# Block mixing S5 scan, window pooling and memory attention, then a feed-forward

A Trainium2 kernel in Tile, and a series of changes to it. Each change is traced through the code, then its result is given.

The kernel walks four query tiles of 512 tokens and sends each through an S5 state-space branch, a windowed-pooling branch and a memory-attention branch, gates them together and applies a feed-forward part. Weights stream in the fixed order of `_SEQ`: `w_emit` loads one block into a `wr` tile, and `split` makes a high part on ScalarE and a low remainder on VectorE or GpSimd, which TensorE combines in three matmuls per product. `wget` emits weights up to `AHEAD` positions in front of the one it returns, into four `wh` and four `wl` slots. Generators in `background` are advanced by `step` between foreground matmul groups, one generator at a time. Tile derives the semaphores from the tile accesses and hands out slots per tag.

## The inputs

The reference program's inputs, by name, type and shape:

~~~text
x_prompt: float32 [1, 2048, 1024]
x_sample: float32 [8, 1, 1024]
mem_prompt: float32 [1, 256, 1024]
cache_mem_k: float32 [1, 8, 256, 4, 128]
cache_mem_v: float32 [1, 8, 256, 4, 128]
state_ssm_re: float32 [1, 8, 32, 64]
state_ssm_im: float32 [1, 8, 32, 64]
state_pool: float32 [1, 8, 15, 512]
g_mix_pre: float32 [1, 1024]
g_mix_post: float32 [1, 1024]
g_ffn_pre: float32 [1, 1024]
g_ffn_post: float32 [1, 1024]
g_mem: float32 [1, 1024]
w_in: float32 [1, 1024, 4608]
w_kv: float32 [1, 1024, 1024]
ssm_lam_re: float32 [1, 32, 64]
ssm_lam_im: float32 [1, 32, 64]
ssm_log_dt: float32 [1, 32]
ssm_b_re: float32 [1, 32, 64, 16]
ssm_b_im: float32 [1, 32, 64, 16]
ssm_c_re: float32 [1, 32, 16, 64]
ssm_c_im: float32 [1, 32, 16, 64]
ssm_d: float32 [1, 512]
ssm_w_glu: float32 [1, 512, 512]
ssm_b_glu: float32 [1, 512]
pool_w: float32 [1, 4, 128, 128]
pool_scale: float32 [1, 512]
w_branch_up: float32 [1, 3, 512, 1024]
w_out: float32 [1, 1024, 1024]
w_ffn_in: float32 [1, 1024, 5632]
w_ffn_out: float32 [1, 2816, 1024]
~~~

## The kernel

This version passes the check below. Parts that the changes do not touch are left out, as marked.

~~~python
import math
from contextlib import ExitStack
import numpy as np
import concourse.bass as bass
import concourse.bacc as bacc
import concourse.tile as tile
from concourse import mybir
from concourse.bass_utils import run_bass_kernel_spmd
from concourse.masks import make_identity
F32 = mybir.dt.float32
F32R = mybir.dt.float32r
I32 = mybir.dt.int32
AF = mybir.ActivationFunctionType
ALU = mybir.AluOpType
AX = mybir.AxisListType.X
MUL, ADD, SUB = ALU.mult, ALU.add, ALU.subtract
P = 128
SEQ = 2048
DM = 1024
KD = DM // P
TQ = 512
NQ = SEQ // TQ
NCK = TQ // 4
NS = 8
QS = 1
BW = 512
NB = BW // P
DFF = 2816
NF = DFF // P
FCH = (6, 6, 5, 5)
FOFF = (0, 6, 12, 17)
NMEM = 256
NH = 4
W520 = TQ + NS
EPS = 1e-6
SCALE = P ** -0.5
GELU_K = 2.0 * math.sqrt(2.0 / math.pi)
MAGIC = 1.5 * 2.0 ** 23
TC_ARGS = {"schedule_with_timeline_sim": True}
AHEAD = 4
STEPS = (2, 3, 1, 1)
ON_POOL = ("us", "gl", "uq", "wk", "wv")
ORDER = ((1, 2, 0), (0, 1, 2), (0, 1, 2), (0, 1, 2))
def _weight_plan():
    us = [("us", i) for i in range(4)]
    glu = [("gl", i) for i in range(2)]
    proj = [("uq", 0), ("uq", 1), ("KT",), ("V",), ("uq", 2), ("uq", 3)]
    proj += [("up", 3), ("up", 2), ("up", 1), ("pw",), ("up", 0)]
    def gates(b):
        r = []
        for j in range(KD):
            if j % 2 == 0:
                r.append(("ub", b, j // 2))
            r.append(("gt", b, j))
        return r
    wo = [("wo", m) for m in range(KD)]
    ffn = []
    for c in range(len(FCH)):
        for f in range(FOFF[c], FOFF[c] + FCH[c]):
            ffn += [("fa", f), ("fb", f)]
        if c > 0:
            ffn += [("fo", c - 1, m) for m in range(KD)]
    ffn += [("fo", len(FCH) - 1, m) for m in range(KD)]
    seq = [("wk", h) for h in range(NH)] + [("wv", i) for i in range(4)] + us
    for q in range(NQ):
        if q > 0:
            seq += glu
        seq += proj
        for b in ORDER[q]:
            if q == 0 and b == 0:
                seq += glu
            seq += gates(b)
        seq += wo
        if q + 1 < NQ:
            seq += us
        seq += ffn
    return seq
_SEQ = _weight_plan()
_STORED = [k for k in dict.fromkeys(_SEQ) if k[0] not in ("KT", "V")]
_WIDX = {k: i for i, k in enumerate(_STORED)}
def _ncols(key):
    if key[0] == "pw":
        return NB * P
    if key[0] == "fo":
        return FCH[key[1]] * P
    return KD * P
def trunk(ctx, tc, nc, I, O):
    V, S, G, T = nc.vector, nc.scalar, nc.gpsimd, nc.tensor
    pool = ctx.enter_context(tc.tile_pool(name="sb", bufs=1))
    psp = ctx.enter_context(tc.tile_pool(name="ps", bufs=1, space=bass.MemoryType.PSUM))
    drp = ctx.enter_context(tc.tile_pool(name="dr", bufs=1, space=bass.MemoryType.DRAM))
    uid = [0]
    BUFS = {"h": 16, "br": 24, "acc": 8, "xr": 3, "U": 7, "G": 2, "PT": 4, "tmp": 7, "rb": 1, "rb2": 1,
            "ops": 4, "wr": 2, "wh": 4, "wl": 4}
    SIZE = {"tmp": 528, "ops": 512, "G": 512, "wr": 1024, "wh": 1024, "wl": 1024}
    def nm(tag):
        uid[0] += 1
        return f"{tag}_{uid[0]}"
    def slot(tag, dt=F32):
        n = nm(tag)
        return pool.tile([P, SIZE.get(tag, W520)], dt, tag=tag, name=n, bufs=BUFS[tag])
    def small(shape, tag, bufs=1, dt=F32):
        n = nm(tag)
        return pool.tile(shape, dt, tag=tag, name=n, bufs=bufs)
    def psum():
        n = nm("pa")
        return psp.tile([P, 512], F32, tag="pa", name=n, bufs=6)
    def psum2():
        n = nm("pb")
        return psp.tile([P, 512], F32, tag="pb", name=n, bufs=2)
    def dram(shape, name):
        return drp.tile(shape, F32, tag=name, name=name, bufs=1)
    def f(ap):
        return ap.bitcast(F32)
    def split(dst_hi, dst_lo, src, eng=None):
        S.activation(dst_hi, src, AF.Copy)
        (eng or V).tensor_tensor(dst_lo, src, f(dst_hi), SUB)
    def blocks(q):
        return [(0, 256), (256, 264)] if q == QS else [(0, 512)]
    def width(q):
        return W520 if q == QS else TQ
    ident = small([P, P], "ident")
    make_identity(nc, ident)
# ... lines 124 to 140 left out
    d_ops = dram([4, 7, P, 512], "d_ops")
    d_x2 = dram([NQ, KD, P, W520], "d_x2")
    d_qs = dram([NH * NS, P], "d_qs")
    d_ps = dram([NH * NS, NMEM], "d_ps")
    d_rb = dram([NQ, P, W520], "d_rb")
    background = []
    def step(n=1):
        while n > 0 and background:
            try:
                next(background[0])
                n -= 1
            except StopIteration:
                background.pop(0)
    def flush():
        step(1 << 30)
    seq = _SEQ
    wstate = {"emit": 0, "cur": 0, "buf": {}}
    def w_emit(i):
        key = seq[i]
        n = _ncols(key)
        raw = slot("wr")
        if key[0] == "KT":
            src = d_kt
        elif key[0] == "V":
            src = d_v
        else:
            src = I["w_all"][_WIDX[key]]
        nc.sync.dma_start(raw[:, :n], src[:, :n])
        hi, lo = slot("wh", F32R), slot("wl", F32R)
        split(hi[:, :n], lo[:, :n], raw[:, :n], G if key[0] in ON_POOL else V)
        wstate["buf"][i] = (hi, lo)
    def wget(*key):
        i = wstate["cur"]
        assert seq[i] == key, (seq[i], key)
        while wstate["emit"] <= min(i + AHEAD, len(seq) - 1):
            w_emit(wstate["emit"])
            wstate["emit"] += 1
        wstate["cur"] += 1
        return wstate["buf"].pop(i)
    def mm3(out, wh, wl, rh, rl, start, stop):
        T.matmul(out, lhsT=wh, rhs=rh, start=start, stop=False)
        T.matmul(out, lhsT=wh, rhs=rl, start=False, stop=False)
        T.matmul(out, lhsT=wl, rhs=rh, start=False, stop=stop)
    def mmk(q, ps, w, act, off=0, first=True, last=True):
        hi, lo = w
        nk = len(act)
        bl = blocks(q)
        for k in range(nk):
            sl = slice(off + k * P, off + (k + 1) * P)
            st, sp = first and k == 0, last and k == nk - 1
            ah, al = act[k]
            for p_, (o, n) in zip(ps, bl):
                T.matmul(p_[:, :n], lhsT=hi[:, sl], rhs=ah[:, o:o + n], start=st, stop=False)
                T.matmul(p_[:, :n], lhsT=hi[:, sl], rhs=al[:, o:o + n], start=False, stop=False)
            for p_, (o, n) in zip(ps, bl):
                T.matmul(p_[:, :n], lhsT=lo[:, sl], rhs=ah[:, o:o + n], start=False, stop=sp)
    def pst(q):
        return [psum() for _ in blocks(q)]
    def each(q, ps):
        return [(p_[:, :n], slice(o, o + n)) for p_, (o, n) in zip(ps, blocks(q))]
    def rsqrt_core(d, v, n):
        a = slot("tmp")[:, :n]
        V.tensor_scalar(d.bitcast(I32), v.bitcast(I32), -0.5, float(0x5F3759DF), MUL, ADD)
        V.tensor_scalar(v, v, -0.5, None, MUL)
        for _ in range(3):
            V.tensor_tensor(a, d, d, MUL)
            V.tensor_tensor(a, a, v, MUL)
            V.scalar_tensor_tensor(d, a, 1.5, d, ADD, MUL)
    def rsqrt_mean(dst, sums, bl):
        for o, n in bl:
            ps = psum2()
            T.matmul(ps[:, :n], lhsT=ones, rhs=sums[:, o:o + n], start=True, stop=True)
            v = slot("tmp")[:, :n]
            V.tensor_scalar(v, ps[:, :n], 1.0 / DM, EPS, MUL, ADD)
            rsqrt_core(dst[:, o:o + n], v, n)
    def rsqrt_scaled(dst, sums, r, bl):
        for o, n in bl:
            ps = psum2()
            T.matmul(ps[:, :n], lhsT=ones, rhs=sums[:, o:o + n], start=True, stop=True)
            v = slot("tmp")[:, :n]
            d = dst[:, o:o + n]
            rr = r[:, o:o + n]
            V.tensor_tensor(v, rr, ps[:, :n], MUL)
            V.tensor_tensor(v, v, rr, MUL)
            V.tensor_scalar(v, v, 1.0 / DM, EPS, MUL, ADD)
            rsqrt_core(d, v, n)
            V.tensor_tensor(d, d, rr, MUL)
    def load_x(q, k):
        t = slot("xr")
        nc.sync.dma_start(t[:, :TQ], I["x_t"][q, :, k, :])
        if q == QS:
            nc.sync.dma_start(t[:, TQ:], I["xs_t"][:, k, :])
        return t
    def diagonal(rb, nt):
        d = small([P, 4], "diag", 2)
        for i in range(nt):
            t = slot("tmp")[:, :P]
            V.tensor_tensor(t, rb[:, i * P:(i + 1) * P], ident, MUL)
            V.tensor_reduce(d[:, i:i + 1], t, AX, ADD)
        return d
    def norm_first(h):
        st = slot("tmp")
        for k in range(KD):
            xt = slot("br")[:, :TQ]
            nc.sync.dma_start(xt, I["x_t"][0, :, k, :])
            hi, lo = slot("h", F32R), slot("h", F32R)
            gk = g_pre[:, k:k + 1]
            S.activation(hi[:, :TQ], xt, AF.Copy, scale=gk)
            V.scalar_tensor_tensor(lo[:, :TQ], xt, gk, f(hi[:, :TQ]), MUL, SUB)
            h.append((hi, lo))
            sq = st if k == 0 else slot("tmp")
            S.activation(sq[:, :TQ], xt, AF.Square)
            if k > 0:
                G.tensor_tensor(st[:, :TQ], st[:, :TQ], sq[:, :TQ], ADD)
        rb = slot("rb2")
        rsqrt_mean(rb, st, [(0, TQ)])
        return rb
    def normed(q, ps):
        if q > 0:
            return each(q, ps)
        t = slot("tmp")
        V.tensor_tensor(t[:, :TQ], rb0[:, :TQ], ps[0], MUL)
        return [(t[:, :TQ], slice(0, TQ))]
    def norm_stats(q):
        n = width(q)
        st = slot("tmp")
        for k in range(KD):
            xt = load_x(q, k)
            if k == 0:
                S.activation(st[:, :n], xt[:, :n], AF.Square)
            else:
                sq = slot("tmp")
                S.activation(sq[:, :n], xt[:, :n], AF.Square)
                G.tensor_tensor(st[:, :n], st[:, :n], sq[:, :n], ADD)
            if k % 2:
                yield
        rb = slot("rb")
        rsqrt_mean(rb, st, blocks(q))
        nc.sync.dma_start(d_rb[q, :, :n], rb[:, :n])
        yield
    def norm_apply(q, h):
        n = width(q)
        rb = slot("rb")
        nc.sync.dma_start(rb[:, :n], d_rb[q, :, :n])
        for k in range(KD):
            xt = load_x(q, k)
            t = slot("tmp")
            V.scalar_tensor_tensor(t[:, :n], xt[:, :n], g_pre[:, k:k + 1], rb[:, :n], MUL, MUL)
            hi, lo = slot("h", F32R), slot("h", F32R)
            split(hi[:, :n], lo[:, :n], t[:, :n])
            h.append((hi, lo))
            yield
    def mem_kv():
        mt = [slot("br") for _ in range(4)]
        for i in range(4):
            nc.sync.dma_start(mt[i][:, :512], I["mem_t"][:, i, :])
        st, sq = slot("tmp"), slot("tmp")
        S.activation(st[:, :512], mt[0][:, :512], AF.Square)
        for i in range(1, 4):
            sq = slot("tmp")
            S.activation(sq[:, :512], mt[i][:, :512], AF.Square)
            V.tensor_tensor(st[:, :512], st[:, :512], sq[:, :512], ADD)
        V.tensor_tensor(st[:, :256], st[:, :256], st[:, 256:512], ADD)
        mh, ml = [], []
        for i in range(4):
            hi, lo = slot("br", F32R), slot("br", F32R)
            for j in range(2):
                sl = slice(j * NMEM, (j + 1) * NMEM)
                gk = g_mem[:, 2 * i + j:2 * i + j + 1]
                S.activation(hi[:, sl], mt[i][:, sl], AF.Copy, scale=gk)
                V.scalar_tensor_tensor(lo[:, sl], mt[i][:, sl], gk, f(hi[:, sl]), MUL, SUB)
                mh.append(hi[:, sl])
                ml.append(lo[:, sl])
        rb = slot("rb")
        rsqrt_mean(rb, st, [(0, NMEM)])
        rv = diagonal(rb, 2)
        for hh in range(NH):
            wh, wl = wget("wk", hh)
# ... lines 319 to 337 left out
        for m in range(2):
# ... lines 339 to 341 left out
            nc.sync.dma_start(O["mv"][:, m, :], t[:, :BW])
    def exp_precise(dst, src, n):
        k, r, p = (slot("tmp")[:, :n] for _ in range(3))
        V.tensor_scalar(k, src, 1.0 / math.log(2.0), MAGIC, MUL, ADD)
        V.tensor_scalar(k, k, -MAGIC, None, ADD)
        V.tensor_scalar(k, k, -126.0, 127.0, ALU.max, ALU.min)
        V.scalar_tensor_tensor(r, k, -0.693359375, src, MUL, ADD)
        V.scalar_tensor_tensor(r, k, 2.12194440e-4, r, MUL, ADD)
        V.tensor_scalar(p, r, 1.0 / 5040.0, None, MUL)
        for c in (1.0 / 720, 1.0 / 120, 1.0 / 24, 1.0 / 6, 0.5, 1.0):
            V.scalar_tensor_tensor(p, p, c, r, ADD, MUL)
        V.tensor_scalar(k.bitcast(I32), k, float(2 ** 23), float(127 * 2 ** 23), MUL, ADD)
        V.scalar_tensor_tensor(dst, p, 1.0, k, ADD, MUL)
# ... lines 355 to 380 left out
    def s5_params():
# ... lines 382 to 406 left out
        def cmul(o, x, y):
            V.tensor_tensor(t0, x[0], y[0], MUL)
            V.tensor_tensor(t1, x[1], y[1], MUL)
            V.tensor_tensor(o[0], t0, t1, SUB)
            V.tensor_tensor(t0, x[0], y[1], MUL)
            V.tensor_tensor(t1, x[1], y[0], MUL)
            V.tensor_tensor(o[1], t0, t1, ADD)
# ... lines 414 to 420 left out
        am1 = zr
        V.tensor_scalar(am1, ar, -1.0, None, ADD)
        V.tensor_tensor(t0, am1, lr, MUL)
        V.tensor_tensor(t1, ai, li, MUL)
# ... lines 425 to 431 left out
    def s5_operators(pre):
# ... lines 433 to 437 left out
        def bc(a, g):
            return a[:, 4 * g:4 * g + 4].unsqueeze(2).to_broadcast([P, 4, 16])
        for g in range(4):
# ... lines 441 to 461 left out
                V.tensor_tensor(t1, bbi, bc(a_i, g), MUL)
                V.tensor_tensor(Bv[0][:, :, 3 - k, :], t0, t1, SUB)
                V.tensor_tensor(t0, bbi, bc(a_r, g), MUL)
                V.tensor_tensor(t1, bbr, bc(a_i, g), MUL)
                V.tensor_tensor(Bv[1][:, :, 3 - k, :], t0, t1, ADD)
            yield
            BD = [slot("br"), slot("br")]
            for c in range(2):
                bd = BD[c][:, :512].rearrange("p (r h s c) -> p r h (s c)", r=4, h=2, s=4)
                V.memset(BD[c][:, :512], 0.0)
                bsrc = Bc[c][:, :256].rearrange("p (r x) -> p r x", r=4)
                for h in range(2):
                    sl = slice(64 * h, 64 * h + 64)
                    S.activation(bd[sl, :, h, :], bsrc[sl], AF.Copy)
                ps = psum2()
                for i in range(4):
                    T.transpose(ps[:, i * P:(i + 1) * P], BD[c][:, i * P:(i + 1) * P], ident)
                ev = slot("br")
                S.activation(ev[:, :512], ps, AF.Copy)
                nc.sync.dma_start(d_ops[g, c], ev[:, :512])
            V.tensor_scalar(t1, ci_, -1.0, None, MUL)
            ps = psum2()
            for i in range(4):
                o = ps[:, i * 16:(i + 1) * 16]
                T.matmul(o, lhsT=BD[0][:, i * P:(i + 1) * P], rhs=cr_[:, i, :], start=True, stop=False)
                T.matmul(o, lhsT=BD[1][:, i * P:(i + 1) * P], rhs=t1[:, i, :], start=False, stop=True)
            kt = slot("tmp")
            ktv = kt[:, :64].rearrange("p (r c) -> p r c", r=4)
            dg = kt[:, 64:128].rearrange("p (r c) -> p r c", r=4)
            V.tensor_tensor(dg, dpp[:, 4 * g:4 * g + 4].unsqueeze(2).to_broadcast([P, 4, 16]),
                            eye.unsqueeze(1).to_broadcast([P, 4, 16]), MUL)
            V.tensor_tensor(ktv, dg, ps[:, :64].rearrange("p (r c) -> p r c", r=4), ADD)
            tp = slot("br")
            V.memset(tp[:, :512], 0.0)
            tpv = tp[:, :512].rearrange("p (r t h c) -> p r h t c", r=4, h=2, t=4)
            for h in range(2):
                for t in range(4):
                    n = 16 * (t + 1)
                    src = 64 * h + 16 * (3 - t)
                    nc.sync.dma_start(tpv[64 * h:64 * h + n, :, h, t, :], ktv[src:src + n])
            nc.sync.dma_start(d_ops[g, 2], tp[:, :512])
            yield
            Wc = [slot("tmp"), slot("tmp")]
            Wv = [t[:, :256].rearrange("p (r s c) -> p r s c", r=4, s=4) for t in Wc]
            for t in range(4):
                a_r, a_i = apow[t + 1]
                V.tensor_tensor(t0, cr_, bc(a_r, g), MUL)
                V.tensor_tensor(t1, ci_, bc(a_i, g), MUL)
                V.tensor_tensor(Wv[0][:, :, t, :], t0, t1, SUB)
                V.tensor_tensor(t0, cr_, bc(a_i, g), MUL)
                V.tensor_tensor(t1, ci_, bc(a_r, g), MUL)
                V.tensor_tensor(t0, t0, t1, ADD)
                V.tensor_scalar(Wv[1][:, :, t, :], t0, -1.0, None, MUL)
            for c in range(2):
                wd = slot("br")
                V.memset(wd[:, :512], 0.0)
                wdv = wd[:, :512].rearrange("p (r t h c) -> p r h t c", r=4, h=2, t=4)
                wsrc = Wc[c][:, :256].rearrange("p (r t c) -> p r t c", r=4, t=4)
                for h in range(2):
                    sl = slice(64 * h, 64 * h + 64)
                    S.activation(wdv[sl, :, h], wsrc[sl], AF.Copy)
                nc.sync.dma_start(d_ops[g, 3 + c], wd[:, :512])
            yield
            tc_, ts_ = slot("br"), slot("br")
            u0 = slot("tmp")
# ... lines 527 to 548 left out
    def ssm_project(q, h):
        ps = [psum() for _ in range(4)]
        pss = psum2() if q == QS else None
        for i in range(4):
            wh, wl = wget("us", i)
            for kk in range(2):
# ... lines 555 to 557 left out
                st, sp = k == 0, k == KD - 1
                outs = [(ps[s], slice(s * P, (s + 1) * P)) for s in range(4)]
                if pss is not None:
                    outs.append((pss[:NS, :], slice(TQ, W520)))
                for o, cs_ in outs:
                    T.matmul(o, lhsT=hi[:, cs_], rhs=wh[:, sl], start=st, stop=False)
                    T.matmul(o, lhsT=hi[:, cs_], rhs=wl[:, sl], start=False, stop=False)
                    T.matmul(o, lhsT=lo[:, cs_], rhs=wh[:, sl], start=False, stop=sp)
        U = [slot("U") for _ in range(4)]
        rs = diagonal(rb0, 4) if q == 0 else None
        for s in range(4):
            for g in range(4):
                dst = U[g][:, :512].rearrange("p (x s c) -> p x s c", x=8, s=4)[:, :, s, :]
                src = ps[s][:, g * P:(g + 1) * P].rearrange("p (x c) -> p x c", x=8)
                S.activation(dst, src, AF.Copy, scale=1.0 if rs is None else rs[:, s:s + 1])
        us = None
        if pss is not None:
            us = slot("U")[:NS, :BW]
            S.activation(us, pss[:NS, :], AF.Copy)
        return U, us
    def s5_group(q, g, U, us, out):
        def op(i):
            t = slot("ops")
            nc.sync.dma_start(t, d_ops[g, i])
            return t
# ... lines 583 to 586 left out
        Ut = slot("U")
        S.activation(Ut[:, :512], pu, AF.Copy)
        yield
        e = []
        for B in (Bre, Bim):
            pe = psum2()
            for i in range(4):
                sl = slice(i * P, (i + 1) * P)
                T.matmul(pe[:, sl], lhsT=B[:, sl], rhs=Ut[:, sl], start=True, stop=True)
            e.append(pe)
        if q == QS:
# ... lines 598 to 624 left out
        gs = slice(4 * g, 4 * g + 4)
        for dst, a, b, o, cy in ((gr, t0, t1, SUB, carry[0]), (gi, t2, t3, ADD, carry[1])):
            V.tensor_copy(v3(dst)[:, :, 0], cy[:, gs])
            V.tensor_tensor(v3(dst)[:, :, 1:P], v3(a)[:, :, 0:P - 1], v3(b)[:, :, 0:P - 1], o)
            V.tensor_tensor(cy[:, gs], v3(a)[:, :, P - 1], v3(b)[:, :, P - 1], o)
        Tp, Wre, Wim = op(2), op(3), op(4)
# ... lines 631 to 633 left out
        for i in range(4):
            sl = slice(i * P, (i + 1) * P)
            T.matmul(pyv[:, i], lhsT=Ut[:, sl], rhs=t3d(Tp[:, sl]), start=True, stop=False)
            T.matmul(pyv[:, i], lhsT=gr[:, sl], rhs=t3d(Wre[:, sl]), start=False, stop=False)
            T.matmul(pyv[:, i], lhsT=gi[:, sl], rhs=t3d(Wim[:, sl]), start=False, stop=True)
        yield
        y = slot("tmp")[:, :512]
# ... lines 641 to 647 left out
        yT = slot("U")
        S.activation(yT[:, :TQ], pt, AF.Copy)
        if q == QS:
            V.tensor_copy(yT[:, TQ:W520], ysT)
        out.append(yT)
        yield
    def s5(q, U, us, out):
        for g in range(4):
            yield from s5_group(q, g, U[g], us, out)
    def gelu(dst, src):
        S.activation(dst, src, AF.Square)
        V.tensor_scalar(dst, dst, 0.044715, 1.0, MUL, ADD)
        V.tensor_tensor(dst, dst, src, MUL)
        S.activation(dst, dst, AF.Sigmoid, scale=GELU_K)
        V.tensor_tensor(dst, dst, src, MUL)
    def sample_state(g, us, Bre, Bim):
        ut = []
# ... lines 665 to 677 left out
        pe = psum2()
        for c, B in enumerate((Bre, Bim)):
            for i in range(4):
                o = (c * 4 + i) * NS
                T.matmul(pe[:, o:o + NS], lhsT=B[:, i * P:(i + 1) * P], rhs=ut[1][:, i, :], start=True, stop=True)
        ev = pe[:, :8 * NS].rearrange("p (c r b) -> p c r b", c=2, r=4)
        hn = small([P, 2, 4, NS], "hn", 1)
# ... lines 685 to 697 left out
    def sample_out(g, samp, Tp, Wre, Wim):
        ut, h0 = samp
        py = psum2()
        for i in range(4):
            sl = slice(i * 32, (i + 1) * 32)
            t0 = slice(i * P, i * P + 32)
            T.matmul(py[:NS, sl], lhsT=ut[:, i, :], rhs=Tp[:, t0], start=True, stop=False)
            T.matmul(py[:NS, sl], lhsT=h0[:, 0, i, :], rhs=Wre[:, t0], start=False, stop=False)
            T.matmul(py[:NS, sl], lhsT=h0[:, 1, i, :], rhs=Wim[:, t0], start=False, stop=True)
        ys = small([NS, P], "ys", 1)
        gelu(ys, py[:NS, :P])
        pt = psum2()
        T.transpose(pt[:, :NS], ys, ident[:NS, :NS])
        ysT = small([P, NS], "ysT", 1)
        V.tensor_copy(ysT, pt[:, :NS])
        return ysT
    def glu(q, yT):
        n = width(q)
        act = []
        for m in range(NB):
            hi, lo = slot("br", F32R), slot("br", F32R)
            split(hi[:, :n], lo[:, :n], yT[m][:, :n], G)
            act.append((hi, lo))
        out = []
        for i in range(2):
            w = wget("gl", i)
            for mi in range(2):
                m = 2 * i + mi
                ps = pst(q)
                mmk(q, ps, w, act, off=mi * NB * P)
                t = slot("tmp")
                for p_, sl in each(q, ps):
                    S.activation(t[:, sl], p_, AF.Sigmoid, bias=bglu[:, m:m + 1])
                V.tensor_tensor(t[:, :n], t[:, :n], yT[m][:, :n], MUL)
                hi, lo = slot("br", F32R), slot("br", F32R)
                split(hi[:, :n], lo[:, :n], t[:, :n])
                out.append((hi, lo))
        return out
    def pool_project(q, m, h):
        n = width(q)
        w = wget("up", m)
        ps = pst(q)
        mmk(q, ps, w, h)
        pbt = slot("tmp")
        pb = pbt[:, :528].rearrange("p (s c) -> p s c", s=4)
        for p_, (o, nn) in zip(ps, blocks(q)):
            ns = min(nn, TQ) // P
            s0 = o // P
            src = p_[:, :ns * P].rearrange("p (s c) -> p s c", c=P)
            if q == 0:
                V.tensor_tensor(pb[:, :, 4:132], rb0[:, :TQ].rearrange("p (s c) -> p s c", c=P), src, MUL)
            else:
                S.activation(pb[:, s0:s0 + ns, 4:132], src, AF.Copy)
        V.tensor_copy(pb[:, :, 0:4], hist[:, m])
        V.tensor_copy(hist[:, m], pb[:, :, 128:132])
        win = 2 << m
        A = slot("tmp")[:, :528].rearrange("p (s c) -> p s c", s=4)
        G.tensor_tensor(A[:, 1:4, 0:132], pb[:, 1:4, 0:132], pb[:, 0:3, 0:132], ADD)
        G.tensor_tensor(A[:, 0, 1:132], pb[:, 0, 1:132], pb[:, 3, 0:131], ADD)
        if m >= 1:
            B = slot("tmp")[:, :528].rearrange("p (s c) -> p s c", s=4)
            G.tensor_tensor(B[:, 2:4, 1:132], A[:, 2:4, 1:132], A[:, 0:2, 1:132], ADD)
            G.tensor_tensor(B[:, 0:2, 1:132], A[:, 0:2, 1:132], A[:, 2:4, 0:131], ADD)
            A = B
        if m >= 2:
            B = slot("tmp")[:, :528].rearrange("p (s c) -> p s c", s=4)
            G.tensor_tensor(B[:, :, 2:132], A[:, :, 2:132], A[:, :, 1:131], ADD)
            A = B
        if m >= 3:
            B = slot("tmp")[:, :528].rearrange("p (s c) -> p s c", s=4)
            G.tensor_tensor(B[:, :, 4:132], A[:, :, 4:132], A[:, :, 2:130], ADD)
            A = B
# ... lines 770 to 772 left out
        V.scalar_tensor_tensor(pd[:, :TQ].rearrange("p (s c) -> p s c", s=4), A[:, :, 4:132], 1.0 / win,
                               pb[:, :, 4:132], MUL, SUB)
        if q == QS:
            hs = small([P, NS, 16], "hs", 1)
# ... lines 777 to 782 left out
        hi, lo = slot("br", F32R), slot("br", F32R)
        split(hi[:, :n], lo[:, :n], pd[:, :n])
        return hi, lo
    def pool_mix(q, m, pd, w):
        ps = pst(q)
        mmk(q, ps, w, [pd], off=m * P)
        hi, lo = slot("br", F32R), slot("br", F32R)
        sc = pscale[:, m:m + 1]
        for p_, sl in each(q, ps):
            S.activation(hi[:, sl], p_, AF.Copy, scale=sc)
            V.scalar_tensor_tensor(lo[:, sl], p_, sc, f(hi[:, sl]), MUL, SUB)
        return hi, lo
    def q_project(q, m, h, qs):
        w = wget("uq", m)
        ps = pst(q)
        mmk(q, ps, w, h)
        hi, lo = slot("br", F32R), slot("br", F32R)
        for p_, sl in normed(q, ps):
            e = min(sl.stop, TQ)
            nn = e - sl.start
            S.activation(hi[:, sl.start:e], p_[:, :nn], AF.Copy)
            V.tensor_tensor(lo[:, sl.start:e], p_[:, :nn], f(hi[:, sl.start:e]), SUB)
        if q == QS:
            V.tensor_copy(qs[:, m, :], ps[-1][:, 256:264])
        return hi, lo
    def scores(q, m, qt, KT):
        hi, lo = qt
        ks = slice(m * NMEM, (m + 1) * NMEM)
        es = []
        for half in range(2):
            ps = psum()
            for j in range(2):
                ts_ = slice((2 * half + j) * P, (2 * half + j + 1) * P)
                o = ps[:, j * NMEM:(j + 1) * NMEM]
                T.matmul(o, lhsT=hi[:, ts_], rhs=KT[0][:, ks], start=True, stop=False)
                T.matmul(o, lhsT=hi[:, ts_], rhs=KT[1][:, ks], start=False, stop=False)
                T.matmul(o, lhsT=lo[:, ts_], rhs=KT[0][:, ks], start=False, stop=True)
            mx = small([P, 6], "mx", 2)
            V.tensor_reduce(mx[:, 0:2], ps.rearrange("p (j m) -> p j m", j=2), AX, ALU.max)
            V.tensor_scalar(mx[:, 0:2], mx[:, 0:2], -SCALE, None, MUL)
            e = slot("tmp")
            for j in range(2):
                sl = slice(j * NMEM, (j + 1) * NMEM)
                S.activation(e[:, sl], ps[:, sl], AF.Exp, bias=mx[:, j:j + 1], scale=SCALE, accum_out=mx[:, 2 + j:3 + j])
            V.reciprocal(mx[:, 4:6], mx[:, 2:4])
            for j in range(2):
                sl = slice(j * NMEM, (j + 1) * NMEM)
                S.activation(e[:, sl], e[:, sl], AF.Copy, scale=mx[:, 4 + j:5 + j])
            es.append(e)
        return es
    def attend(q, m, es, Vw):
        pp = [psum2() for _ in range(2)]
        for half in range(2):
            for j in range(2):
                s = 2 * half + j
                for mt in range(2):
                    T.transpose(pp[mt][:, s * P:(s + 1) * P],
                                es[half][:, j * NMEM + mt * P:j * NMEM + (mt + 1) * P], ident)
        pT = [slot("PT", F32R) for _ in range(4)]
        for mt in range(2):
            split(pT[2 * mt][:, :TQ], pT[2 * mt + 1][:, :TQ], pp[mt])
        po = psum()
        for mt in range(2):
            vs = slice(mt * BW + m * P, mt * BW + (m + 1) * P)
            mm3(po, Vw[0][:, vs], Vw[1][:, vs], pT[2 * mt][:, :TQ], pT[2 * mt + 1][:, :TQ], mt == 0, mt == 1)
        oh, ol = slot("br", F32R), slot("br", F32R)
        split(oh[:, :TQ], ol[:, :TQ], po)
        return oh, ol
    def sample_attention(qs, o_mem):
        pt = psum2()
        T.transpose(pt[:NH * NS, :P], qs.rearrange("p h b -> p (h b)"), ident)
        qrow = small([NH * NS, P], "qrow")
        S.activation(qrow, pt[:NH * NS, :P], AF.Copy)
        nc.sync.dma_start(d_qs, qrow)
        sc = small([P, 2, NS, NH], "sc")
        qv = d_qs.rearrange("(h b) d -> b h d", b=NS)
        for b in range(NS):
            qb = slot("U")
            nc.sync.dma_start(qb[:, :512].rearrange("p (h d) -> p h d", h=NH),
                              qv[b].unsqueeze(0).to_broadcast([P, NH, P]))
            for mt in range(2):
                kc = slot("U")
                nc.sync.dma_start(kc[:, :512], I["ck"][b, mt])
                G.tensor_tensor(kc[:, :512], kc[:, :512], qb[:, :512], MUL)
                V.tensor_reduce(sc[:, mt, b, :], kc[:, :512].rearrange("p (h d) -> p h d", h=NH), AX, ADD)
                yield
        pp = psum2()
        for mt in range(2):
            T.transpose(pp[:NH * NS, mt * P:(mt + 1) * P], sc[:, mt].rearrange("p b h -> p (b h)"), ident)
        mx = small([NH * NS, 4], "smx")
        V.tensor_reduce(mx[:, 0:1], pp[:NH * NS, :NMEM], AX, ALU.max)
        V.tensor_scalar(mx[:, 0:1], mx[:, 0:1], -SCALE, None, MUL)
        e = small([NH * NS, NMEM], "se_s")
        S.activation(e, pp[:NH * NS, :NMEM], AF.Exp, bias=mx[:, 0:1], scale=SCALE, accum_out=mx[:, 1:2])
        V.reciprocal(mx[:, 2:3], mx[:, 1:2])
        V.tensor_scalar(e, e, mx[:, 2:3], None, MUL)
        nc.sync.dma_start(d_ps, e)
        yield
        os_ = small([P, NS, NH], "os")
        dv = d_ps.rearrange("(b h) m -> b h m", b=NS)
        for b in range(NS):
            for hp in range(2):
                pb = slot("U")
                nc.sync.dma_start(pb[:, :512].rearrange("p (h m) -> p h m", h=2),
                                  dv[b, 2 * hp:2 * hp + 2].unsqueeze(0).to_broadcast([P, 2, NMEM]))
                vc = slot("U")
                nc.sync.dma_start(vc[:, :512], I["cv_t"][:, b, hp])
                G.tensor_tensor(vc[:, :512], vc[:, :512], pb[:, :512], MUL)
                V.tensor_reduce(os_[:, b, 2 * hp:2 * hp + 2], vc[:, :512].rearrange("p (h m) -> p h m", h=2), AX, ADD)
                yield
        for m in range(NH):
            hi, lo = o_mem[m]
            split(hi[:, TQ:W520], lo[:, TQ:W520], os_[:, :, m])
        yield
    def projections(q, h, br):
        qs = small([P, NH, NS], "qs") if q == QS else None
        o_mem, pd, es, qt = [], {}, {}, []
        ns = 2 if q == 0 else 0
        qt.append(q_project(q, 0, h, qs))
        step(ns)
        qt.append(q_project(q, 1, h, qs))
        KT = wget("KT")
        es[0] = scores(q, 0, qt[0], KT)
        Vw = wget("V")
        step(ns)
        qt.append(q_project(q, 2, h, qs))
        o_mem.append(attend(q, 0, es[0], Vw))
        es[1] = scores(q, 1, qt[1], KT)
        step(ns)
        qt.append(q_project(q, 3, h, qs))
        if q == QS:
            background.append(sample_attention(qs, o_mem))
            step(2)
        o_mem.append(attend(q, 1, es[1], Vw))
        es[2] = scores(q, 2, qt[2], KT)
        step(ns)
        pd[3] = pool_project(q, 3, h)
        o_mem.append(attend(q, 2, es[2], Vw))
        es[3] = scores(q, 3, qt[3], KT)
        step(ns)
        pd[2] = pool_project(q, 2, h)
        o_mem.append(attend(q, 3, es[3], Vw))
        step(ns)
        pd[1] = pool_project(q, 1, h)
        step(ns)
        w = wget("pw")
        pd[0] = pool_project(q, 0, h)
        step(ns)
        o_pool = {}
        for m in (3, 2, 1, 0):
            o_pool[m] = pool_mix(q, m, pd[m], w)
        br[1] = [o_pool[m] for m in range(NB)]
        br[2] = o_mem
    def gates(q, b, first, last, h, ob, acc, out):
        n = width(q)
        wub = None
        for j in range(KD):
            if j % 2 == 0:
# ... lines 941 to 945 left out
            mmk(q, pu, wub, ob, off=(j % 2) * NB * P)
            step(STEPS[q])
            if first:
                acc.append(slot("acc"))
            t = acc[j] if first else slot("tmp")
            for (g_, sl), (u_, _) in zip(normed(q, pg), each(q, pu)):
                S.activation(t[:, sl], g_, AF.Sigmoid)
                V.tensor_tensor(t[:, sl], t[:, sl], u_, MUL)
            if not first:
                (V if last else G).tensor_tensor(acc[j][:, :n], acc[j][:, :n], t[:, :n], ADD)
            if last:
                hi, lo = slot("br", F32R), slot("br", F32R)
                split(hi[:, :n], lo[:, :n], acc[j][:, :n])
# ... lines 959 to 1000 left out
    def ffn_in(q, c, h2, rb2):
# ... lines 1002 to 1021 left out
        return out
    def ffn_out(q, c, ft, z, last):
        n = width(q)
        st = slot("tmp") if last else None
# ... lines 1026 to 1059 left out
    def run(*gens):
        for gen in gens:
            for _ in gen:
                pass
    def s5_first(U, yT):
        pre = s5_params()
        yield
        ops = s5_operators(pre)
        for g in range(4):
            for mark in ops:
                yield
                if mark == "done":
                    break
            yield from s5_group(0, g, U[g], None, yT)
# ... lines 1074 to 1123 left out
_OUTS = {
# ... lines 1125 to 1127 left out
def _pack(a):
# ... lines 1129 to 1131 left out
    def kt(w):
        k = w.shape[0] // P
        return w.reshape(k, P, -1).transpose(1, 0, 2).reshape(P, -1)
# ... lines 1135 to 1189 left out
    d["eye16"] = c(np.tile(np.eye(16, dtype=np.float32), (8, 1)))
# ... lines 1191 to 1196 left out
def kernel(**inputs):
    arrays = _pack({k: np.asarray(v) for k, v in inputs.items()})
    nc = bacc.Bacc("TRN2", target_bir_lowering=False, num_devices=1)
    I = {k: nc.dram_tensor("in_" + k, v.shape, F32, kind="ExternalInput").ap() for k, v in arrays.items()}
    O = {k: nc.dram_tensor("out_" + k, s, F32, kind="ExternalOutput").ap() for k, s in _OUTS.items()}
# ... lines 1202 to 1215 left out
~~~

## The check

Each version is built for the chip and then run in the instruction-level simulator with its race detector on. The run must end, and the outputs must be finite and agree with the reference within bounds. A version can fail by a data race (a PSUM bank conflict among them), a semaphore race, a deadlock, NaN or inf, wrong values, a read of memory that it has not written, or a refusal by the build. The simulator fills memory that was never written with NaN and refuses most reads of bytes that still belong to an earlier tile. Tile gives a tile its slot at its first write; tiles of one tag take their slots in the order in which the code first writes them, while other ready work may be reordered; a deadlock over slots is found when the kernel is built.

## Change 1, to the kernel above

~~~diff
--- before.py
+++ after.py
@@ -36,7 +36,7 @@
 SCALE = P ** -0.5
 GELU_K = 2.0 * math.sqrt(2.0 / math.pi)
 MAGIC = 1.5 * 2.0 ** 23
-TC_ARGS = {"schedule_with_timeline_sim": True}
+TC_ARGS = {"linearize": True}
 AHEAD = 4
 STEPS = (2, 3, 1, 1)
 ON_POOL = ("us", "gl", "uq", "wk", "wv")
@@ -740,14 +740,10 @@
         mmk(q, ps, w, h)
         pbt = slot("tmp")
         pb = pbt[:, :528].rearrange("p (s c) -> p s c", s=4)
-        for p_, (o, nn) in zip(ps, blocks(q)):
+        for i, (p_, (o, nn)) in enumerate(zip(ps, blocks(q))):
             ns = min(nn, TQ) // P
             s0 = o // P
-            src = p_[:, :ns * P].rearrange("p (s c) -> p s c", c=P)
-            if q == 0:
-                V.tensor_tensor(pb[:, :, 4:132], rb0[:, :TQ].rearrange("p (s c) -> p s c", c=P), src, MUL)
-            else:
-                S.activation(pb[:, s0:s0 + ns, 4:132], src, AF.Copy)
+            S.activation(pb[:, s0:s0 + ns, 4:132], p_[:, :ns * P].rearrange("p (s c) -> p s c", c=P), AF.Copy)
         V.tensor_copy(pb[:, :, 0:4], hist[:, m])
         V.tensor_copy(hist[:, m], pb[:, :, 128:132])
         win = 2 << m
@@ -797,7 +793,7 @@
         ps = pst(q)
         mmk(q, ps, w, h)
         hi, lo = slot("br", F32R), slot("br", F32R)
-        for p_, sl in normed(q, ps):
+        for p_, sl in each(q, ps):
             e = min(sl.stop, TQ)
             nn = e - sl.start
             S.activation(hi[:, sl.start:e], p_[:, :nn], AF.Copy)
@@ -827,7 +823,7 @@
             V.reciprocal(mx[:, 4:6], mx[:, 2:4])
             for j in range(2):
                 sl = slice(j * NMEM, (j + 1) * NMEM)
-                S.activation(e[:, sl], e[:, sl], AF.Copy, scale=mx[:, 4 + j:5 + j])
+                V.tensor_scalar(e[:, sl], e[:, sl], mx[:, 4 + j:5 + j], None, MUL)
             es.append(e)
         return es
     def attend(q, m, es, Vw):
~~~

The change sets TC_ARGS to linearize, drops the rb0 multiply from pool_project and q_project for the first query tile, and moves the softmax normalisation in scores to VectorE. Two things are to be checked: whether q_project and pool_project at q == 0 yield values scaled by rb0, and whether each wh and wl tile that w_emit writes AHEAD of use gets a slot in code order.

`norm_first` fills `hi` with `S.activation(hi[:, :TQ], xt, AF.Copy, scale=gk)`, so `h` carries x times `g_pre` and no per-token factor; that factor sits in the returned `rb`. The new `pool_project` copies PSUM with `AF.Copy`, and `q_project` iterates over `each(q, ps)`, which hands back the same PSUM columns. At `q == 0` both results lack the rb0 factor. This departure concerns values, which exist only once a finished build runs, so the slots are met first.

`wget` begins with `cur` and `emit` at 0 and loops `while wstate["emit"] <= min(i + AHEAD, len(seq) - 1)`. With `AHEAD = 4` its first call runs `w_emit` five times, for 0 to 4. Each writes a new `wh` tile through `S.activation(dst_hi, src, AF.Copy)`, and `BUFS` gives `"wh": 4`.

Tiles 0 to 3 fill the four slots. Their matmuls receive them only through `return wstate["buf"].pop(i)`, behind the loop. With `"linearize"` code order is the schedule: the fifth activation waits for a slot, the slot for tile 0's matmuls, and those stand behind the fifth activation. The build deadlocks.

Verdict: it deadlocks.

Result: the version deadlocked.

~~~text
DeadlockException: Deadlock detected!
Tile wh_47_185 (needed by I-187, InstActivation from kernel.py::116) is waiting for a slot of tag 'wh' of pool 'sb' (bufs=4); all of that tag's slots are held by wh_35_161, wh_38_167, wh_41_173, wh_44_179.
If the tiles on a line above must be live at the same time, raise bufs= for their tag or give some of them another tag.
  line 1198, in kernel: with tile.TileContext(nc, **TC_ARGS) as tc, ExitStack() as ctx:
~~~

## Change 2, to the kernel above

~~~diff
--- before.py
+++ after.py
@@ -36,7 +36,7 @@
 SCALE = P ** -0.5
 GELU_K = 2.0 * math.sqrt(2.0 / math.pi)
 MAGIC = 1.5 * 2.0 ** 23
-TC_ARGS = {"schedule_with_timeline_sim": True}
+TC_ARGS = {"linearize": True}
 AHEAD = 4
 STEPS = (2, 3, 1, 1)
 ON_POOL = ("us", "gl", "uq", "wk", "wv")
~~~

The change replaces the timeline-simulated scheduling option in TC_ARGS with linearize and leaves the kernel body as it is. Two things are to be checked: whether each wh and wl tile that w_emit writes AHEAD of its use finds one of the four slots released in code order, and whether tiles that background generators hold across a yield leave the foreground enough U, tmp and pb slots.

`_weight_plan` starts `seq` with four `("wk", h)` keys at 0 to 3 and `("wv", 0)` at 4. `wstate` starts at `"emit": 0, "cur": 0`, so `wget("wk", hh)` with `hh` 0 emits while `emit <= 4`, which is five `w_emit` calls before it returns. Raw tiles manage with two `wr` slots, since `split` in the same call is their last reader. The `wh` tag has four slots: calls 0 to 3 take one each, and call 4 asks for a fifth in `S.activation(dst_hi, src, AF.Copy)`.

A `wh` slot comes free after the matmuls that read it. The caller gets tile 0 from `wstate["buf"].pop(i)`, one line after the loop has ended, so every matmul on tiles 0 to 3 is later code. `"linearize"` keeps instructions in code order, so no matmul may pass the waiting activation. Activation 4 waits for tile 0, tile 0 for its matmuls, and the matmuls for activation 4.

The U, tmp and pb question is never reached: `ssm_project` and `projections` ask for `"us"` and `"uq"`, from index 8 on. The build deadlocks on `wh`.

Verdict: it deadlocks.

Result: the version deadlocked.

~~~text
DeadlockException: Deadlock detected!
Tile wh_47_185 (needed by I-187, InstActivation from kernel.py::116) is waiting for a slot of tag 'wh' of pool 'sb' (bufs=4); all of that tag's slots are held by wh_35_161, wh_38_167, wh_41_173, wh_44_179.
If the tiles on a line above must be live at the same time, raise bufs= for their tag or give some of them another tag.
  line 1202, in kernel: with tile.TileContext(nc, **TC_ARGS) as tc, ExitStack() as ctx:
~~~

## Change 3, to the kernel above

~~~diff
--- before.py
+++ after.py
@@ -468,7 +468,7 @@
             BD = [slot("br"), slot("br")]
             for c in range(2):
                 bd = BD[c][:, :512].rearrange("p (r h s c) -> p r h (s c)", r=4, h=2, s=4)
-                V.memset(BD[c][:, :512], 0.0)
+                G.memset(BD[c][:, :512], 0.0)
                 bsrc = Bc[c][:, :256].rearrange("p (r x) -> p r x", r=4)
                 for h in range(2):
                     sl = slice(64 * h, 64 * h + 64)
@@ -492,7 +492,7 @@
                             eye.unsqueeze(1).to_broadcast([P, 4, 16]), MUL)
             V.tensor_tensor(ktv, dg, ps[:, :64].rearrange("p (r c) -> p r c", r=4), ADD)
             tp = slot("br")
-            V.memset(tp[:, :512], 0.0)
+            G.memset(tp[:, :512], 0.0)
             tpv = tp[:, :512].rearrange("p (r t h c) -> p r h t c", r=4, h=2, t=4)
             for h in range(2):
                 for t in range(4):
@@ -514,7 +514,7 @@
                 V.tensor_scalar(Wv[1][:, :, t, :], t0, -1.0, None, MUL)
             for c in range(2):
                 wd = slot("br")
-                V.memset(wd[:, :512], 0.0)
+                G.memset(wd[:, :512], 0.0)
                 wdv = wd[:, :512].rearrange("p (r t h c) -> p r h t c", r=4, h=2, t=4)
                 wsrc = Wc[c][:, :256].rearrange("p (r t c) -> p r t c", r=4, t=4)
                 for h in range(2):
~~~

The change moves the zero fills of BD, tp and wd in s5_operators from VectorE to GpSimd. Two things are to be checked: whether every S.activation copy and every DMA into bd, wdv and tpv lands after the G.memset of the same tile, and whether the G.memset first writes take br slots in an order that leaves no wait cycle with the other GpSimd work.

`G.memset(BD[c][:, :512], 0.0)` covers all 512 columns, and `S.activation(bd[sl, :, h, :], bsrc[sl], AF.Copy)` then overwrites part of the same tile. `wdv` is filled the same way, `tpv` by `nc.sync.dma_start`. Each is a second write to a tracked tile, so it waits on the memset's completion. By the GPSIMD page of the Trainium skill, that completion means the data has landed in SBUF for all eight cores. The next readers are TensorE and DMA, so no GpSimd instruction reads another core's partitions. The zeros lie underneath, as required.

The memset stays the first write, at the same code position, so `br` slots go out in the same order. Between two yields the printed lines of `s5_operators` take at most two `BD`, two `ev` and one `tp`, five tiles. The foreground's peak at a `step` in `projections` is four `o_mem` pairs and four `pd` pairs, 16. That makes 21 of 24 slots.

A memset therefore needs only a release by accesses earlier in the code, as it did on VectorE in the kernel above. GpSimd work placed after it in the code is not among them, so its queue closes no circle.

Verdict: it passes the check.

Result: the version passed the check.

## Change 4, to the kernel above

~~~diff
--- before.py
+++ after.py
@@ -857,11 +857,11 @@
         sc = small([P, 2, NS, NH], "sc")
         qv = d_qs.rearrange("(h b) d -> b h d", b=NS)
         for b in range(NS):
-            qb = slot("U")
+            qb = slot("xr")
             nc.sync.dma_start(qb[:, :512].rearrange("p (h d) -> p h d", h=NH),
                               qv[b].unsqueeze(0).to_broadcast([P, NH, P]))
             for mt in range(2):
-                kc = slot("U")
+                kc = slot("xr")
                 nc.sync.dma_start(kc[:, :512], I["ck"][b, mt])
                 G.tensor_tensor(kc[:, :512], kc[:, :512], qb[:, :512], MUL)
                 V.tensor_reduce(sc[:, mt, b, :], kc[:, :512].rearrange("p (h d) -> p h d", h=NH), AX, ADD)
@@ -882,10 +882,10 @@
         dv = d_ps.rearrange("(b h) m -> b h m", b=NS)
         for b in range(NS):
             for hp in range(2):
-                pb = slot("U")
+                pb = slot("xr")
                 nc.sync.dma_start(pb[:, :512].rearrange("p (h m) -> p h m", h=2),
                                   dv[b, 2 * hp:2 * hp + 2].unsqueeze(0).to_broadcast([P, 2, NMEM]))
-                vc = slot("U")
+                vc = slot("xr")
                 nc.sync.dma_start(vc[:, :512], I["cv_t"][:, b, hp])
                 G.tensor_tensor(vc[:, :512], vc[:, :512], pb[:, :512], MUL)
                 V.tensor_reduce(os_[:, b, 2 * hp:2 * hp + 2], vc[:, :512].rearrange("p (h m) -> p h m", h=2), AX, ADD)
~~~

The change allocates qb, kc, pb and vc in sample_attention from the xr tag, which has three slots, instead of the U tag, which has seven. Two things are to be checked: whether three xr slots cover qb held across yields together with kc and any load_x tiles written meanwhile, and whether each DMA into a reused xr slot waits for the earlier tile's last reader.

Per `b`, `qb` is written once and read by `G.tensor_tensor(kc[:, :512], kc[:, :512], qb[:, :512], MUL)` for `mt` 0 and 1, so it lives across the first `yield`. `kc` is loaded, multiplied and reduced before each `yield`; `pb` and `vc` also have their last reader before theirs. A suspended generator thus holds at most one `xr` tile, a running one at most two. The printed callers of `load_x`, `norm_stats` and `norm_apply`, read each `xt` in the iteration that loads it, and `step` advances only `background[0]`. In the printed code's order the peak is two, `qb` with `kc` or `pb` with `vc`, against `"xr": 3`. The tile width is 520 columns, and 512 are used.

One `b` writes three tiles: `qb`, `kc`, `kc`. The next `qb` reuses a slot after its holder's accessors have completed: the GpSimd multiply for a `qb`, `V.tensor_reduce` for a `kc`. By the DMA page of the Trainium skill, a semaphore wait is made by the issuing sequencer before dispatch, so the DMA moves no byte earlier.

Those readers depend on loads issued earlier from the same sync queue. The wait therefore ends, and no live tile is overwritten.

Verdict: it passes the check.

Result: the version passed the check.
